# A change to a kernel

A Trainium2 kernel in Tile. Each change is traced through the code before it is run; then its result is given, and at the end why.

## The inputs

From the reference program:

~~~python
D_MODEL = 1024
BATCH = 1
SEQ = 512
DEPTH = 1
LRU_WIDTH = D_MODEL // 4
LRU_BLOCKS = 4
LRU_BLOCK_W = LRU_WIDTH // LRU_BLOCKS
LRU_CONV = 4
LRU_C = 8.0
GLA_HEADS = 4
GLA_DV = (D_MODEL // 4) // GLA_HEADS
GLA_DK = GLA_DV // 2
GLA_GATE_RANK = 16
GLA_TAU = 16.0
GLA_CHUNK = 64
MOBA_HEADS = 8
MOBA_DH = (D_MODEL // 2) // MOBA_HEADS
MOBA_BLOCK = 256
MOBA_TOPK = 3
MOBA_Q_CHUNK = 128
REL_BUCKETS = 32
REL_MAX_DIST = 128
D_FF = -(-8 * D_MODEL // (3 * 256)) * 256
GLA_QK_W = GLA_HEADS * GLA_DK
GLA_V_W = GLA_HEADS * GLA_DV
MOBA_W = MOBA_HEADS * MOBA_DH
D_MIX = LRU_WIDTH + GLA_V_W + MOBA_W
IN_SPLITS = (LRU_WIDTH, LRU_WIDTH, GLA_QK_W, GLA_QK_W, GLA_V_W, GLA_GATE_RANK, GLA_V_W, MOBA_W, MOBA_W, MOBA_W)
D_IN = sum(IN_SPLITS)
RMS_EPS = 1e-6
NEG_INF = -1e30
kernel_name = "hymba_rglru_gla_moba_sandwich"
_drawn_inputs = setup_inputs
def setup_inputs(seed: int = 0) -> dict:
    key = jax.random.key(seed)
    ks = jax.random.split(key, 24)
    f32 = jnp.float32
    L = DEPTH
    def nrm(k, shape, scale):
        return jax.random.normal(k, shape, f32) * scale
    u = jax.random.uniform(ks[12], (L, LRU_WIDTH), f32, 0.9, 0.999) ** (1.0 / LRU_C)
    return {
        'x': nrm(ks[0], (BATCH, SEQ, D_MODEL), 1.0),
        'pre_mix_norm': 1.0 + nrm(ks[1], (L, D_MODEL), 0.02),
        'post_mix_norm': 1.0 + nrm(ks[2], (L, D_MODEL), 0.02),
        'pre_ffn_norm': 1.0 + nrm(ks[3], (L, D_MODEL), 0.02),
        'post_ffn_norm': 1.0 + nrm(ks[4], (L, D_MODEL), 0.02),
        'w_in': nrm(ks[5], (L, D_MODEL, D_IN), D_MODEL ** -0.5),
        'w_out': nrm(ks[6], (L, D_MIX, D_MODEL), D_MIX ** -0.5),
        'lru_conv_w': nrm(ks[7], (L, LRU_CONV, LRU_WIDTH), LRU_CONV ** -0.5),
        'lru_conv_b': nrm(ks[8], (L, LRU_WIDTH), 0.01),
        'lru_wa': nrm(ks[9], (L, LRU_BLOCKS, LRU_BLOCK_W, LRU_BLOCK_W), LRU_BLOCK_W ** -0.5),
        'lru_ba': nrm(ks[10], (L, LRU_WIDTH), 0.01),
        'lru_wx': nrm(ks[11], (L, LRU_BLOCKS, LRU_BLOCK_W, LRU_BLOCK_W), LRU_BLOCK_W ** -0.5),
        'lru_bx': nrm(ks[13], (L, LRU_WIDTH), 0.01),
        'lru_lambda': jnp.log(u) - jnp.log1p(-u),
        'gla_gate_w2': nrm(ks[14], (L, GLA_GATE_RANK, GLA_QK_W), GLA_GATE_RANK ** -0.5),
        'gla_gate_b': nrm(ks[15], (L, GLA_QK_W), 0.01),
        'gla_norm': 1.0 + nrm(ks[16], (L, GLA_V_W), 0.02),
        'rel_bias': nrm(ks[17], (REL_BUCKETS, MOBA_HEADS), 0.2),
        'w_ffn_gate': nrm(ks[18], (L, D_MODEL, D_FF), D_MODEL ** -0.5),
        'w_ffn_up': nrm(ks[19], (L, D_MODEL, D_FF), D_MODEL ** -0.5),
        'w_ffn_down': nrm(ks[20], (L, D_FF, D_MODEL), D_FF ** -0.5),
    }
def setup_inputs(seed=0):
    import zlib
    import numpy as np
    out = dict(_drawn_inputs(seed))
    spreads = {}
    factors = {'post_mix_norm': 3.405,
     'pre_ffn_norm': 3.634,
     'post_ffn_norm': 17.602,
     'lru_ba': 64.0,
     'lru_bx': 64.0,
     'gla_gate_b': 8.0,
     'gla_norm': 4.248,
     'lru_conv_b': 4.052,
     'rel_bias': 3.23}
    for name, (base, spread) in spreads.items():
        noise = np.random.default_rng([zlib.crc32(name.encode()), seed]).standard_normal(out[name].shape)
        drawn = base * np.exp(spread * noise) if base else spread * noise
        out[name] = __import__('jax').numpy.asarray(drawn.astype(out[name].dtype))
    for name, factor in factors.items():
        out[name] = (out[name] * factor).astype(out[name].dtype)
    return out
~~~

## The kernel

This version passes the check below. Parts that the changes do not touch are left out, as marked.

~~~python
from contextlib import ExitStack
import numpy as np
import concourse.bass as bass
import concourse.tile as tile
from concourse import mybir
from concourse._compat import with_exitstack
from concourse.masks import make_identity
F32 = mybir.dt.float32
F32R = mybir.dt.float32r
AF = mybir.ActivationFunctionType
ALU = mybir.AluOpType
AX = mybir.AxisListType
PSUM = bass.MemoryType.PSUM
DRAM = bass.MemoryType.DRAM
S = 512
D = 1024
DC = D // 128
NT = S // 128
DFF = 2816
NF = DFF // 128
EPS = 1e-6
NEG = -1e30
HEADS = 8
BUCKETS = 32
REL_MAX = 128
ZW = 383
WARM = (19, 0)
LRU_D = 8.7
LRU_E = 1.6
GLA_D = 3.9
GLA_0 = 1.0
LATE_LO = True
LOADS = (1, 2, 2, 4)
START = "S0 R0 C00 C01 T01 D0 B1 R1 T00 H00 W1 L00 C11 C10 M00 H01 T11 L01 S2 T10 R2 H10 L10 H11 M01 M10 L11 M11 C20 T20 C21 W2 B3 T21 H20 R3 L20 M02 H21 M12 M20 C30 T30 H30 C31 L21 M21 M22 L30 T31 M30 H31 L31 M31 M32"
Z_D = 11.2
QK_D = 0.0
ENG = {mybir.EngineType.PE}
FINE_ATT = True
FINE_LRU = True
SM_D = 2.9
NEXT_D = 0.3
PT_D = 2.1
PT_0 = 3.2
KV_A = 4.2
KV_B = 0.0
ON_D = 1.8
GLR_D = 3.9
KET_D = 5.3
LRU_S = 2.9
LRU_0 = 4.3
QB = 1
QKB = 2
SPR_D = 0.3
def bucket_starts():
    n = np.arange(S)
    nf = np.maximum(n, 1).astype(np.float32)
    half = BUCKETS // 2
    large = half + (np.log(nf / np.float32(half)) / np.float32(np.log(REL_MAX / half))
                    * np.float32(BUCKETS - half)).astype(np.int32)
    b = np.where(n < half, n, np.minimum(large, BUCKETS - 1))
    return [int(np.searchsorted(b, i)) for i in range(BUCKETS)] + [S]
class Weave:
    def __init__(self):
        self.now = 0.0
        self.side = []
    def add(self, gen, delay=0.0):
        self.side.append([self.now + delay, gen, None])
# ... lines 68 to 81 left out
    def main(self, dur, fn):
        fn()
        self.now += dur
        self.run()
    def drain(self, idle=0.3):
        while self.side:
            self.now += idle
            self.run()
@with_exitstack
def tile_hybrid_layer(ctx: ExitStack, tc: tile.TileContext,
                      x, pre_mix_norm, post_mix_norm, pre_ffn_norm, post_ffn_norm, w_in, w_out,
                      conv_w, conv_b, wa, ba, wx, bx, lam, gate_w2, gate_b, gla_norm, rel_bias,
                      w_gate, w_up, w_down, out):
    nc = tc.nc
    V = nc.vector
    pool = lambda **k: ctx.enter_context(tc.tile_pool(**k))
    const = pool(name="const", bufs=1)
    wraw = pool(name="wraw", bufs=4)
    whl = pool(name="whl", bufs=4)
    small = pool(name="small", bufs=8)
    psum = pool(name="psum", bufs=4, space=PSUM)
    dram = pool(name="dram", bufs=1, space=DRAM)
    W = Weave()
    w_in, w_out, w_gate, w_up, w_down = (w[0] for w in (w_in, w_out, w_gate, w_up, w_down))
    def bank(tag):
        return psum.tile([128, 512], F32, name=tag, tag=tag)
    def split_psum(ph, hi, lo, scale=None):
        if scale is None:
            nc.scalar.activation(hi, ph, AF.Copy)
            V.tensor_tensor(out=lo, in0=ph, in1=hi.bitcast(F32), op=ALU.subtract)
        else:
            nc.scalar.activation(hi, ph, AF.Copy, scale=scale)
            V.scalar_tensor_tensor(out=lo, in0=ph, scalar=scale, in1=hi.bitcast(F32),
                                   op0=ALU.mult, op1=ALU.subtract)
    def split_sbuf(t, hi, lo, eng=None):
        nc.scalar.activation(hi, t, AF.Copy)
        (eng or V).tensor_tensor(out=lo, in0=t, in1=hi.bitcast(F32), op=ALU.subtract)
    def col_chunk(w, c0, nch, col, width):
        return w[c0 * 128:(c0 + nch) * 128, col:col + width].rearrange("(c p) n -> p c n", p=128)
    chunks = []
    def add(key, src, late=False):
        chunks.append((key, src, late))
    def add_cols(key, w, col, width=256, cuts=(4, 4)):
        c0 = 0
        for i, n in enumerate(cuts):
            add((key, i), col_chunk(w, c0, n, col, width))
            c0 += n
    GV_CUTS = (3, 3, 2)
    MV_CUTS = (2, 2, 2, 2)
    add_cols("gv", w_in, 768, 272, GV_CUTS)
    add_cols("lru_x", w_in, 0)
    add_cols("gqk", w_in, 512)
    add_cols("mq0", w_in, 1296)
    add_cols("mk0", w_in, 1808)
    add_cols("mv", w_in, 2320, 512, MV_CUTS)
    add_cols("mq1", w_in, 1552)
    add_cols("mk1", w_in, 2064)
    add_cols("lru_g", w_in, 256)
    add_cols("g_out", w_in, 1040)
    KORD = [4, 5, 0, 1, 2, 3, 6, 7]
    for i, k in enumerate(KORD):
        add(("wo", k), w_out[k * 128:(k + 1) * 128, :], i >= 4)
    for f in range(0, NF, 2):
        add_cols(("gate", f), w_gate, f * 128)
        add_cols(("up", f), w_up, f * 128)
    for f in range(NF):
        add(("down", f), w_down[f * 128:(f + 1) * 128, :])
    where = {c[0]: i for i, c in enumerate(chunks)}
    ready = {}
    state = dict(fine=True, load=0, split=0, ahead=0)
    late = {}
    def pump_load(n):
        while state["load"] < min(n, len(chunks)):
            key, src, _ = chunks[state["load"]]
            t = wraw.tile([128, 1024], F32, name="wraw")
            if len(src.shape) == 3:
                w = src.shape[1] * src.shape[2]
                dst = t[:, :w].rearrange("p (c n) -> p c n", c=src.shape[1])
            else:
                w = src.shape[1]
                dst = t[:, :w]
            nc.sync.dma_start(dst, src)
            ready[key] = (t, w, src.shape)
            state["load"] += 1
    def pump_split(n, eng=None):
        while state["split"] < min(n, len(chunks)):
            key, src, lt = chunks[state["split"]]
            if lt and "pool" not in late:
                break
            pump_load(state["split"] + 1)
            t, w, shp = ready[key]
            p = late["pool"] if lt else whl
            hi = p.tile([128, 1024], F32R, name="whi")
            lo = p.tile([128, 1024], F32R, name="wlo")
            for c in (slice(0, w // 2), slice(w // 2, w)) if state["fine"] else (slice(0, w),):
                split_sbuf(t[:, c], hi[:, c], lo[:, c], eng)
            if len(shp) == 3:
                hi, lo = (q[:, :w].rearrange("p (c n) -> p c n", c=shp[1]) for q in (hi, lo))
            ready[key] = (hi, lo)
            state["split"] += 1
    def get(key, ahead=None):
        i = where[key]
        ahead = state["ahead"] if ahead is None else ahead
        pump_split(i + 1)
        pump_load(i + 5)
        pump_split(i + 1 + ahead)
        return ready[key]
    mixp = tc.alloc_tile_pool(name="mixp", bufs=1, side="left")
    mixH = mixp.tile([128, 8, S], F32R, name="mixH")
    mixL = mixp.tile([128, 8, S], F32R, name="mixL")
    htp = tc.alloc_tile_pool(name="htp", bufs=1, side="left")
    hH = htp.tile([128, DC, S], F32R, name="hH")
    hL = htp.tile([128, DC, S], F32R, name="hL")
    sp = tc.alloc_tile_pool(name="startp", bufs=2, side="right")
    def rstd_of(ss, n, width):
        v = small.tile([128, 16], F32, name="rs")
        V.tensor_scalar(out=v[:, :n], in0=ss, scalar1=1.0 / width, scalar2=EPS, op0=ALU.mult, op1=ALU.add)
        o = small.tile([128, 16], F32, name="rstd")
        nc.gpsimd.tensor_tensor(out=o[:, :n], in0=v[:, :n], in1=mhalf[:, :n], op=ALU.pow)
        return o
    def square(t, pl, cs=slice(0, D)):
        junk = pl.tile([128, D], F32, name="nh")
        ss = small.tile([128, 1], F32, name="ss")
        nc.scalar.activation(junk[:, cs], xt[t][:, cs], AF.Square, accum_out=ss)
        return ss
    def transpose_half(t, h, dst_hi, dst_lo, half):
        p = bank("at")
        for c in range(4):
            cc = half * 4 + c
            nc.tensor.transpose(p[:, c * 128:(c + 1) * 128], h[:, cc * 128:(cc + 1) * 128], ident)
        pv = p.rearrange("p (c n) -> p c n", c=4)
        sl = (slice(None), slice(half * 4, half * 4 + 4), slice(t * 128, (t + 1) * 128))
        split_psum(pv, dst_hi[sl], dst_lo[sl])
    def post_norm(pl, po, xtile, g, dst=None):
        ss = small.tile([128, 2], F32, name="ss2")
        rs = small.tile([128, 2], F32, name="rs2")
        y = []
        for half in range(2):
            cs = slice(half * 512, (half + 1) * 512)
            junk = pl.tile([128, 512], F32, name="pj")
            nc.scalar.activation(junk, po[half], AF.Square, accum_out=ss[:, half:half + 1])
            if half == 0:
                V.tensor_scalar(out=ss[:, 0:1], in0=ss[:, 0:1], scalar1=EPS * D, scalar2=None, op0=ALU.add)
            else:
                V.tensor_scalar(out=rs[:, 0:1], in0=ss[:, 1:2], scalar1=ss[:, 0:1], scalar2=1.0 / D,
                                op0=ALU.add, op1=ALU.mult)
                nc.gpsimd.tensor_tensor(out=rs[:, 1:2], in0=rs[:, 0:1], in1=mhalf[:, :1], op=ALU.pow)
            yy = pl.tile([128, 512], F32, name="py")
            V.tensor_tensor(out=yy, in0=po[half], in1=g[:, cs], op=ALU.mult)
            y.append(yy)
        for half in range(2):
            cs = slice(half * 512, (half + 1) * 512)
            V.scalar_tensor_tensor(out=xtile[:, cs], in0=y[half], scalar=rs[:, 1:2], in1=xtile[:, cs],
                                   op0=ALU.mult, op1=ALU.add)
            if dst is not None:
                nc.sync.dma_start(dst[:, cs], xtile[:, cs])
    def mm3(ps, lh, ll, rh, rl, start, stop):
        nc.tensor.matmul(ps, lhsT=lh, rhs=rh, start=start, stop=False)
        nc.tensor.matmul(ps, lhsT=lh, rhs=rl, start=False, stop=False)
        nc.tensor.matmul(ps, lhsT=ll, rhs=rh, start=False, stop=stop)
    def unit_fm(ps, key, rh, rl, i, j, c, tok=slice(0, S)):
        hi, lo = get((key, i))
        cs = slice(j * 128, (j + 1) * 128)
        cc = 4 * i + c
        mm3(ps[j][:, tok], hi[:, c, cs], lo[:, c, cs], rh[:, cc, tok], rl[:, cc, tok], cc == 0, cc == DC - 1)
    def part_fm(ps, key, rh, rl, i, tok=slice(0, S), js=(0, 1)):
        for j in js:
            for c in range(4):
                W.main(0.645 * (tok.stop - tok.start) / S, lambda: unit_fm(ps, key, rh, rl, i, j, c, tok))
    def proj_fm(key):
        ps = [bank("mm") for _ in range(2)]
        for i in range(2):
            part_fm(ps, key, hH, hL, i)
        return ps
    def part_tm(o, key, width, cuts, t, i, late_lo=False):
        ts = slice(t * 128, (t + 1) * 128)
        c0 = sum(cuts[:i])
        def one(c, k):
            hi, lo = get((key, i))
            cc = c0 + c
            lhs, rhs = ((hH, hi), (hH, lo), (hL, hi))[k]
            nc.tensor.matmul(o, lhsT=lhs[:, cc, ts], rhs=rhs[:, c, :], start=cc == 0 and k == 0,
                             stop=cc == DC - 1 and k == 2)
        if late_lo:
            for k in range(3):
                for c in range(cuts[i]):
                    W.main(0.215 * width / S, lambda: one(c, k))
        else:
            for c in range(cuts[i]):
                def unit():
                    for k in range(3):
                        one(c, k)
                W.main(0.645 * width / S, unit)
    def proj_tm(key, width, cuts):
        ps = [bank("mm") for _ in range(NT)]
        for i in range(len(cuts)):
            for t in range(NT):
                part_tm(ps[t][:, :width], key, width, cuts, t, i)
        return ps
    HALVES = (slice(0, S // 2), slice(S // 2, S))
    xt = [sp.tile([128, D], F32, name=f"x{t}", bufs=1) for t in range(NT)]
    gsb = sp.tile([128, D], F32, name="gsb", bufs=1)
# ... lines 284 to 288 left out
    ident = const.tile([128, 128], F32)
    make_identity(nc, ident)
    mhalf = const.tile([128, 16], F32)
    nc.gpsimd.memset(mhalf, -0.5)
    NV = 19
    vcol = const.tile([128, NV], F32)
    vecs = {}
    def vec(name, j):
        c = vecs[name] + j
        return vcol[:, c:c + 1]
    pe_order = ctx.enter_context(tc.manual_schedule(engines=ENG))
    with tc.manual_schedule():
# ... lines 301 to 305 left out
        h = [sp.tile([128, D], F32, name=f"h{t}", bufs=1) for t in range(NT)]
        sums, rstd, tp, gv = {}, {}, {}, [bank("mm") for _ in range(NT)]
        def sq_act(t):
            sums[t] = square(t, sp)
        def sq_dve(t):
            junk = sp.tile([128, D], F32, name="nh")
            sums[t] = small.tile([128, 1], F32, name="ss")
            V.tensor_tensor_reduce(out=junk, in0=xt[t], in1=xt[t], op0=ALU.mult, op1=ALU.add,
                                   scale=1.0, scalar=0.0, accum_out=sums[t])
        def sq_both(t):
            a = square(t, sp, slice(0, D // 2))
            junk = sp.tile([128, D], F32, name="nh")
            b = small.tile([128, 1], F32, name="ss")
            cs = slice(D // 2, D)
            V.tensor_tensor_reduce(out=junk[:, cs], in0=xt[t][:, cs], in1=xt[t][:, cs], op0=ALU.mult, op1=ALU.add,
                                   scale=1.0, scalar=EPS * D, accum_out=b)
            sums[t] = (a, b)
        def rs(t):
            if isinstance(sums[t], tuple):
                a, b = sums[t]
                v = small.tile([128, 1], F32, name="ss")
                V.tensor_scalar(out=v, in0=a, scalar1=b, scalar2=1.0 / D, op0=ALU.add, op1=ALU.mult)
                rstd[t] = small.tile([128, 16], F32, name="rstd")
                nc.gpsimd.tensor_tensor(out=rstd[t][:, :1], in0=v, in1=mhalf[:, :1], op=ALU.pow)
            else:
                rstd[t] = rstd_of(sums[t], 1, D)
        def scale(t, half):
            cs = slice(half * 512, (half + 1) * 512)
            V.scalar_tensor_tensor(out=h[t][:, cs], in0=xt[t][:, cs], scalar=rstd[t][:, 0:1], in1=gsb[:, cs],
                                   op0=ALU.mult, op1=ALU.mult)
        def flip(t, half):
            p = tp[t, half] = bank("at")
            for c in range(4):
                cc = half * 4 + c
                nc.tensor.transpose(p[:, c * 128:(c + 1) * 128], h[t][:, cc * 128:(cc + 1) * 128], ident)
        def part(t, half):
            sl = (slice(None), slice(half * 4, half * 4 + 4), slice(t * 128, (t + 1) * 128))
            return tp[t, half].rearrange("p (c n) -> p c n", c=4), hH[sl], hL[sl]
        def hi(t, half):
            p, a, b = part(t, half)
            nc.scalar.activation(a, p, AF.Copy)
        def lo(t, half):
            p, a, b = part(t, half)
            V.tensor_tensor(out=b, in0=p, in1=a.bitcast(F32), op=ALU.subtract)
        def wsplit(i, eng):
            pump_split(i + 1, eng)
        def mm(t, i):
            part_tm(gv[t][:, :272], "gv", 272, GV_CUTS, t, i, LATE_LO)
        ops = dict(B=sq_both, S=sq_act, Q=sq_dve, R=rs, C=scale, T=flip, H=hi, L=lo, M=mm,
                   W=lambda i: wsplit(i, nc.gpsimd), D=lambda i: wsplit(i, V))
        for step in START.split():
            ops[step[0]](*(int(c) for c in step[1:]))
        state["ahead"] = 2
        state["fine"] = FINE_LRU
    sp.release()
    qkp = tc.alloc_tile_pool(name="qkp", bufs=1, side="right")
    kz = [qkp.tile([128, 2, S], F32R, name=f"kz{j}") for j in range(2)]
    vrow = const.tile([NV, 128], F32)
    r = 0
    for name, src, n in (("conv_w", conv_w, 8), ("conv_b", conv_b, 2), ("ba", ba, 2), ("bx", bx, 2),
                         ("lam", lam, 2), ("gate_b", gate_b, 1), ("gla_norm", gla_norm, 2)):
        if name == "conv_w":
            src = src[0].rearrange("w (a b) -> (w a) b", b=128)
        else:
            src = src.rearrange("o (a b) -> (o a) b", b=128)
        nc.sync.dma_start(vrow[r:r + n, :], src)
        vecs[name] = r
        r += n
    bdw = {}
    for nm, w in (("wa", wa), ("wx", wx)):
        t = htp.tile([128, 2, 128], F32, name=f"bd_{nm}")
        V.memset(t, 0.0)
        for half in range(2):
            nc.sync.dma_start(t[half * 64:(half + 1) * 64, :, half * 64:(half + 1) * 64],
                                w[0].rearrange("(j e) i o -> e i j o", e=2)[half])
        bdw[nm] = t
    gw2 = htp.tile([16, 128], F32, name="gw2")
    nc.sync.dma_start(gw2, gate_w2[0])
    pv = bank("at")
    nc.tensor.transpose(pv[:, :NV], vrow, ident[:NV, :NV])
    V.tensor_copy(vcol, pv[:, :NV])
    gp = tc.alloc_tile_pool(name="gp", bufs=1, side="right")
    def tg(shape=(128, S)):
        t = gp.tile([128, S + 3], F32, name="g", tag="g", bufs=10)
        if len(shape) == 3:
            return t[:, :shape[1] * shape[2]].rearrange("p (a b) -> p a b", a=shape[1])
        return t[:shape[0], :shape[1]]
    lamv = vcol[:, vecs["lam"]:vecs["lam"] + 2]
    sc = htp.tile([128, 16], F32, name="sc")
    e, z, z2, acc, m, w8, w4 = (sc[:, 2 * i:2 * i + 2] for i in range(7))
    lru_h = []
    ket = gp.tile([128, NT, 2, 128], F32, name="ket")
    vtok = gp.tile([128, NT, 256], F32, name="vtok")
    glr = gp.tile([128, NT, 16], F32, name="glr")
    rmask = htp.tile([128, 8, 64], F32, name="rmask")
    amask = htp.tile([128, 128], F32, name="amask")
    def softplus_lam():
        V.tensor_scalar(out=z, in0=lamv, scalar1=-1.0, scalar2=None, op0=ALU.mult)
        V.tensor_scalar(out=m, in0=z, scalar1=0.0, scalar2=None, op0=ALU.max)
        V.tensor_tensor(out=z, in0=lamv, in1=z, op=ALU.max)
        nc.scalar.activation(e, z, AF.Exp, scale=-1.0)
        V.tensor_scalar(out=z, in0=e, scalar1=2.0, scalar2=None, op0=ALU.add)
        V.reciprocal(z, z)
        V.tensor_tensor(out=z, in0=z, in1=e, op=ALU.mult)
        V.tensor_tensor(out=z2, in0=z, in1=z, op=ALU.mult)
        V.tensor_scalar(out=acc, in0=z2, scalar1=1.0 / 15, scalar2=1.0 / 13, op0=ALU.mult, op1=ALU.add)
        for d in (11, 9, 7, 5, 3, 1):
            V.tensor_tensor(out=acc, in0=acc, in1=z2, op=ALU.mult)
            V.tensor_scalar(out=acc, in0=acc, scalar1=1.0 / d, scalar2=None, op0=ALU.add)
        V.tensor_tensor(out=acc, in0=acc, in1=z, op=ALU.mult)
        V.scalar_tensor_tensor(out=m, in0=acc, scalar=2.0, in1=m, op0=ALU.mult, op1=ALU.add)
        V.tensor_scalar(out=w8, in0=m, scalar1=-8.0, scalar2=None, op0=ALU.mult)
        V.tensor_scalar(out=w4, in0=m, scalar1=4.0, scalar2=None, op0=ALU.mult)
    def lru_gen(ps):
        xcs, rs, us, las, lts = [], [], [], [], []
# ... lines 421 to 453 left out
        for j in range(2):
# ... lines 455 to 458 left out
            hh = mixp.tile([128, S], F32, name=f"lruh{j}")
# ... lines 460 to 463 left out
    def gla_gen():
# ... lines 465 to 474 left out
        V.tensor_scalar(out=gm, in0=pz, scalar1=vec("gate_b", 0), scalar2=0.0, op0=ALU.add, op1=ALU.min)
        nc.scalar.activation(ga, ga, AF.Exp, scale=-1.0)
        nc.scalar.activation(ga, ga, AF.Ln, bias=1.0)
        V.tensor_tensor(out=gm, in0=gm, in1=ga, op=ALU.subtract)
        V.tensor_tensor_scan(out=cum, data0=rmask.rearrange("p a b -> p (a b)"), data1=gm, initial=0.0,
                             op0=ALU.mult, op1=ALU.add)
# ... lines 481 to 484 left out
        V.tensor_tensor(out=e3.rearrange("p (a b) -> p a b", b=64),
                        in0=cum3[:, :, 63:64].to_broadcast([128, 8, 64]), in1=cum3, op=ALU.subtract)
# ... lines 487 to 489 left out
        ps = got["gqk"]
        qd, kd, ke = tg(), tg(), tg()
        V.tensor_tensor(out=ke, in0=ps[1], in1=e3, op=ALU.mult)
        V.scalar_tensor_tensor(out=qd, in0=ps[0], scalar=32.0 ** -0.5, in1=e1, op0=ALU.mult, op1=ALU.mult)
        V.tensor_tensor(out=kd, in0=ps[1], in1=e2, op=ALU.mult)
        qdz = gp.tile([128, NT, 4, 128], F32, name="qdz")
# ... lines 496 to 505 left out
        stt = gp.tile([128, 8, 256], F32, name="stt")
# ... lines 507 to 524 left out
        on = gp.tile([128, NT, 256], F32, name="on")
        for t in range(NT):
# ... lines 527 to 546 left out
            sq = gp.tile([128, 256], F32, name="sq", bufs=2)
            nc.scalar.activation(sq, po[:, :256], AF.Square)
            ss = small.tile([128, 4], F32, name="ss4")
# ... lines 550 to 556 left out
        for j in range(2):
# ... lines 558 to 560 left out
            y = mixp.tile([128, S], F32, name=f"ygla{j}")
# ... lines 562 to 573 left out
    relT = htp.tile([HEADS, BUCKETS], F32, name="relT")
    nc.sync.dma_start(relT, rel_bias.rearrange("b h -> h b"))
    rel31 = htp.tile([128, HEADS], F32, name="rel31")
# ... lines 577 to 579 left out
    brev = htp.tile([HEADS, ZW], F32, name="brev")
    nc.gpsimd.memset(brev[:, 256:ZW], -NEG)
    for b in range(BUCKETS):
        lo, hi = starts[b], min(starts[b + 1], 256)
# ... lines 584 to 586 left out
    bscr = dram.tile([HEADS, 128, ZW], F32, name="bscr")
    nc.gpsimd.dma_start(bscr, brev[:, None, :].to_broadcast([HEADS, 128, ZW]))
    def half(e):
        return slice(64 * e, 64 * e + 64)
    def cross_gen(dst, srcs):
        for e in range(2):
            nc.sync.dma_start(dst[half(1 - e), e, :].bitcast(F32), srcs[e].bitcast(F32))
        yield 0.0, 0.0
    def evac_q(ps):
        o = []
        for j in range(2):
            qs = qkp.tile([128, 2, S], F32R, name="qs", bufs=QKB)
            lo = qkp.tile([128, S], F32R, name="ql", bufs=QB)
# ... lines 600 to 607 left out
    def evac_k(ps):
        o = []
        for j in range(2):
            ks = qkp.tile([128, 2, S], F32R, name="ks", bufs=QKB)
            for e in range(2):
                nc.scalar.activation(ks[half(e), e, :], ps[j][half(e), :], AF.Copy)
            for e in range(2):
                V.tensor_tensor(out=kz[j][half(e), e, :], in0=ps[j][half(e), :],
                                in1=ks[half(e), e, :].bitcast(F32), op=ALU.subtract)
            W.add(cross_gen(ks, [ks[half(e), e, :] for e in range(2)]), SPR_D)
            o.append((ks, kz[j]))
        return o
# ... lines 620 to 633 left out
    ap = tc.alloc_tile_pool(name="ap", bufs=1, side="right")
    v2 = ap.tile([128, NT, HEADS, 128], F32R, name="v2")
# ... lines 636 to 638 left out
    def load_trev(h):
        t = ap.tile([128, S], F32, name="trev", bufs=2)
        nc.gpsimd.tensor_copy(t[:, 0:256], rel31[:, h:h + 1].to_broadcast([128, 256]))
        nc.gpsimd.dma_start(t[:, 256:512], bass.AP(tensor=bscr.tensor, offset=bscr.offset + h * 128 * ZW + 127,
                                                   ap=[[ZW - 1, 128], [1, 256]]))
        trev[h] = t
    cur = {}
    done = set()
    def att_gen(h):
# ... lines 648 to 655 left out
        T = trev.pop(h)
        P = []
        rsum = small.tile([128, 4], F32, name="rsum")
        rr = small.tile([128, 4], F32, name="rr")
        for t in range(NT):
# ... lines 661 to 665 left out
            pt = ap.tile([128, n], F32, name=f"P{t}", bufs=2)
            mx = small.tile([128, 1], F32, name="mx")
# ... lines 668 to 676 left out
        po = bank("at")
        prev = None
        def av(kt, hi, lo):
            n = S - 128 * kt
            o = po[:, kt * 128:]
            nc.tensor.matmul(o, lhsT=v2[:, kt, h, :], rhs=hi[:, :n], start=kt == 0, stop=False)
            nc.tensor.matmul(o, lhsT=v2[:, kt, h, :], rhs=lo[:, :n], start=False, stop=kt == NT - 1)
            return 2 * n / 2400.0
        for kt in range(NT):
# ... lines 686 to 690 left out
            hi = ap.tile([128, S], F32R, name="ph", bufs=3)
            lo = ap.tile([128, S], F32R, name="pl", bufs=3)
# ... lines 693 to 696 left out
            prev = (kt, hi, lo)
            yield d, PT_D if kt else PT_0
        d = av(*prev)
        if e == 0:
            cur["yt"] = ap.tile([128, S], F32, name="yt", bufs=2)
        yt = cur["yt"]
        ol = ap.tile([64, S], F32, name="ol", bufs=1)
        nc.scalar.activation(ol, po[64:128, :], AF.Copy)
        V.tensor_tensor(out=yt[es, :], in0=po[0:64, :], in1=ol, op=ALU.add)
        if e == 1:
            split_sbuf(yt, mixH[:, 4 + h // 2, :], mixL[:, 4 + h // 2, :])
        done.add(h)
        yield d, 0.0
    def set_qk():
        qk[1] = list(zip(q1, k1))
        yield 0.0, 0.0
    load_trev(0)
    state["fine"] = FINE_ATT
    W.add(att_gen(0), 0.5)
    q1 = evac_q(proj_fm("mq1"))
    k1 = evac_k(proj_fm("mk1"))
    W.add(set_qk(), SPR_D + 0.5)
    def gate_mix(ps, func, other, j0):
        for j in range(2):
            gl = ap.tile([128, S], F32, name="gl", bufs=1)
            nc.scalar.activation(gl, ps[j], func)
            V.tensor_tensor(out=gl, in0=gl, in1=other[j], op=ALU.mult)
            split_sbuf(gl, mixH[:, j0 + j, :], mixL[:, j0 + j, :])
    gate_mix(proj_fm("lru_g"), AF.Gelu_apprx_tanh, lru_h, 0)
    gate_mix(proj_fm("g_out"), AF.Silu, ygla, 2)
    htp.release()
    late["pool"] = tc.alloc_tile_pool(name="wlate", bufs=4, side="left")
    po = {}
    def wo_unit(t, i):
        k = KORD[i]
        while k >= 4 and not {2 * (k - 4), 2 * (k - 4) + 1} <= done:
            W.now += 0.3
            W.run()
        ts = slice(t * 128, (t + 1) * 128)
        hi, lo = get(("wo", k))
        for half in range(2):
            cs = slice(half * 512, (half + 1) * 512)
            W.main(0.645, lambda: mm3(po[t][half], mixH[:, k, ts], mixL[:, k, ts], hi[:, cs], lo[:, cs],
                                      i == 0, i == 7))
    for t in range(2):
        po[t] = [bank("mm"), bank("mm")]
        for i in range(6):
            wo_unit(t, i)
    W.drain()
    ap.release()
    qkp.release()
    gains = tc.alloc_tile_pool(name="gains", bufs=2, side="right")
    g2 = gains.tile([128, D], F32, name="gain")
    nc.sync.dma_start(g2, post_mix_norm.broadcast_to([128, D]))
    xres = tc.alloc_tile_pool(name="xres", bufs=1, side="right")
    xt = []
    for t in range(NT):
        a = xres.tile([128, D], F32, name=f"xr{t}")
        nc.sync.dma_start(a, x[0, t * 128:(t + 1) * 128])
        xt.append(a)
    h2p = tc.alloc_tile_pool(name="h2p", bufs=1, side="right")
    h2H = h2p.tile([128, DC, S], F32R, name="h2H")
    h2L = h2p.tile([128, DC, S], F32R, name="h2L")
    np_ = tc.alloc_tile_pool(name="np", bufs=2, side="right")
    g3 = gains.tile([128, D], F32, name="gain")
    nc.sync.dma_start(g3, pre_ffn_norm.broadcast_to([128, D]))
    hn = {}
    def tr(t):
        for half in range(2):
            transpose_half(t, hn[t], h2H, h2L, half)
    def norms(t):
        post_norm(np_, po[t], xt[t], g2)
        rs = rstd_of(square(t, np_), 1, D)
        hn[t] = np_.tile([128, D], F32, name="hn")
        V.scalar_tensor_tensor(out=hn[t], in0=xt[t], scalar=rs[:, 0:1], in1=g3, op0=ALU.mult, op1=ALU.mult)
    for t in range(2):
        for i in range(6, 8):
            wo_unit(t, i)
        norms(t)
    for t in range(2, NT):
        po[t] = [bank("mm"), bank("mm")]
        for i in range(8):
            if i == 4 and t == 2:
                tr(0)
            if i == 7 and t == 2:
                tr(1)
            if i == 7 and t == 3:
                tr(2)
            wo_unit(t, i)
        norms(t)
    pss0 = {nm: [bank(tag), bank(tag)] for nm, tag in (("gate", "mm"), ("up", "at"))}
    for tok in HALVES:
        for nm in ("gate", "up"):
            for i in range(2):
                if tok is HALVES[0] and nm == "up" and i == 1:
                    tr(NT - 1)
                part_fm(pss0[nm], (nm, 0), h2H, h2L, i, tok)
    np_.release()
    late["pool"].release()
    mixp.release()
    state["fine"] = False
    g4 = gains.tile([128, D], F32, name="gain")
    nc.sync.dma_start(g4, post_ffn_norm.broadcast_to([128, D]))
    atp = tc.alloc_tile_pool(name="atp", bufs=1, side="left")
    aH = atp.tile([128, NF, S], F32R, name="aH")
    aL = atp.tile([128, NF, S], F32R, name="aL")
    fp = tc.alloc_tile_pool(name="fp", bufs=2, side="left")
    for f in range(0, NF, 2):
        pss = pss0
        if f:
            pss = {nm: [bank(tag), bank(tag)] for nm, tag in (("gate", "mm"), ("up", "at"))}
            for nm in ("gate", "up"):
                for i in range(2):
                    part_fm(pss[nm], (nm, f), h2H, h2L, i)
        for j in range(2):
            sg = fp.tile([128, S], F32, name="sg")
            nc.scalar.activation(sg, pss["gate"][j], AF.Silu)
            V.tensor_tensor(out=sg, in0=pss["up"][j], in1=sg, op=ALU.mult)
            split_sbuf(sg, aH[:, f + j, :], aL[:, f + j, :])
    fp.release()
    h2p.release()
    op = tc.alloc_tile_pool(name="op", bufs=2, side="right")
    po = [[bank(tg_), bank(tg_)] for tg_ in ("mm", "mm", "at", "at")]
    LAST = 4
    def down(f, t, halves=(0, 1)):
        hi, lo = get(("down", f))
        ts = slice(t * 128, (t + 1) * 128)
        for half in halves:
            cs = slice(half * 512, (half + 1) * 512)
            mm3(po[t][half], aH[:, f, ts], aL[:, f, ts], hi[:, cs], lo[:, cs], f == 0, f == NF - 1)
    for f in range(NF - LAST):
        for t in range(NT):
            down(f, t)
    for t in range(NT):
        for fs in ((NF - LAST, NF - 1), (NF - 1, NF)) if t == 0 else ((NF - LAST, NF),):
            for half in range(2):
                for f in range(*fs):
                    down(f, t, (half,))
        post_norm(op, po[t], xt[t], g4, out[0, t * 128:(t + 1) * 128])
    op.release()
    xres.release()
    gains.release()
    atp.release()
_INS = ['x', 'pre_mix_norm', 'post_mix_norm', 'pre_ffn_norm', 'post_ffn_norm', 'w_in', 'w_out',
        'lru_conv_w', 'lru_conv_b', 'lru_wa', 'lru_ba', 'lru_wx', 'lru_bx', 'lru_lambda',
        'gla_gate_w2', 'gla_gate_b', 'gla_norm', 'rel_bias', 'w_ffn_gate', 'w_ffn_up', 'w_ffn_down']
_OUTS = [((1, 512, 1024), 'float32')]
def kernel(**inputs):
    import concourse.bacc as _bacc
    from concourse.bass_utils import run_bass_kernel_spmd as _run
    nc = _bacc.Bacc("TRN2", target_bir_lowering=False, num_devices=1)
    arrays, args = {}, []
    for name in _INS:
        a = np.ascontiguousarray(inputs[name])
        arrays[f"in_{name}_dram"] = a
        args.append(nc.dram_tensor(f"in_{name}_dram", a.shape, mybir.dt.from_np(a.dtype),
                                   kind="ExternalInput").ap())
    for i, (shape, dtype) in enumerate(_OUTS):
        args.append(nc.dram_tensor(f"out_{i}_dram", shape, mybir.dt.from_np(np.dtype(dtype)),
                                   kind="ExternalOutput").ap())
    with tile.TileContext(nc) as tc:
        tile_hybrid_layer(tc, *args)
    r = _run(nc, [arrays], core_ids=[0])
    return r.results[0]["out_0_dram"]
~~~

## The check

Each version is built for the chip and then run in the instruction-level simulator with its race detector on. The run must end, and the outputs must be finite and agree with the reference within bounds. A version can fail by a data race, a semaphore race, a deadlock, NaN or inf, wrong values, a read of memory that it has not written, or a refusal by the build. The simulator fills memory that was never written with NaN and refuses most reads of bytes that still belong to an earlier tile. Tile gives a tile its slot at its first write; tiles of one tag take their slots in the order in which the code first writes them, while other ready work may be reordered; a deadlock over slots is found when the kernel is built. The race detector takes semaphore waits and drains, with what follows from them, as order. Queue order serves between TensorE's matmuls and transposes, except in the row-tile case below; on another engine it does not order a compute instruction's write after an earlier compute instruction's read, whatever the distance. It also counts as data races, when nothing orders them, two engines on one PSUM bank and 32-partition quadrant, reads included; two matmuls from different row tiles of one tiling mode into one bank and quadrant; and two Pool instructions in which different Q7 cores both read or both write the same 16 partitions, the cores being counted from each operand's start partition. A wait on an engine's compute instruction covers its earlier compute instructions. Most reads of SBUF or PSUM bytes last written under another tensor's name are refused, padding included.

## Change 1, to the kernel above

~~~diff
--- before.py
+++ after.py
@@ -141,11 +141,8 @@
     KORD = [4, 5, 0, 1, 2, 3, 6, 7]
     for i, k in enumerate(KORD):
         add(("wo", k), w_out[k * 128:(k + 1) * 128, :], i >= 4)
-    for f in range(0, NF, 2):
-        add_cols(("gate", f), w_gate, f * 128)
-        add_cols(("up", f), w_up, f * 128)
-    for f in range(NF):
-        add(("down", f), w_down[f * 128:(f + 1) * 128, :])
+    add_cols(("gate", 0), w_gate, 0)
+    add_cols(("up", 0), w_up, 0)
     where = {c[0]: i for i, c in enumerate(chunks)}
     ready = {}
     state = dict(fine=True, load=0, split=0, ahead=0)
@@ -204,7 +201,7 @@
         ss = small.tile([128, 1], F32, name="ss")
         nc.scalar.activation(junk[:, cs], xt[t][:, cs], AF.Square, accum_out=ss)
         return ss
-    def transpose_half(t, h, dst_hi, dst_lo, half):
+    def transpose_half(t, h, dst_hi, dst_lo, dst, half):
         p = bank("at")
         for c in range(4):
             cc = half * 4 + c
@@ -212,13 +209,14 @@
         pv = p.rearrange("p (c n) -> p c n", c=4)
         sl = (slice(None), slice(half * 4, half * 4 + 4), slice(t * 128, (t + 1) * 128))
         split_psum(pv, dst_hi[sl], dst_lo[sl])
-    def post_norm(pl, po, xtile, g, dst=None):
+        nc.scalar.activation(dst[sl], pv, AF.Copy)
+    def post_norm(pl, po, xtile, g, dst=None, junk_of=None):
         ss = small.tile([128, 2], F32, name="ss2")
         rs = small.tile([128, 2], F32, name="rs2")
         y = []
         for half in range(2):
             cs = slice(half * 512, (half + 1) * 512)
-            junk = pl.tile([128, 512], F32, name="pj")
+            junk = junk_of() if junk_of else pl.tile([128, 512], F32, name="pj")
             nc.scalar.activation(junk, po[half], AF.Square, accum_out=ss[:, half:half + 1])
             if half == 0:
                 V.tensor_scalar(out=ss[:, 0:1], in0=ss[:, 0:1], scalar1=EPS * D, scalar2=None, op0=ALU.add)
@@ -360,7 +358,7 @@
     sp.release()
     qkp = tc.alloc_tile_pool(name="qkp", bufs=1, side="right")
     kz = [qkp.tile([128, 2, S], F32R, name=f"kz{j}") for j in range(2)]
-    vrow = const.tile([NV, 128], F32)
+    vrow = htp.tile([NV, 128], F32, name="vrow")
     r = 0
     for name, src, n in (("conv_w", conv_w, 8), ("conv_b", conv_b, 2), ("ba", ba, 2), ("bx", bx, 2),
                          ("lam", lam, 2), ("gate_b", gate_b, 1), ("gla_norm", gla_norm, 2)):
@@ -745,29 +743,34 @@
     W.drain()
     ap.release()
     qkp.release()
+    h2p = tc.alloc_tile_pool(name="h2p", bufs=1, side="right")
+    h2H = h2p.tile([128, DC, S], F32R, name="h2H")
+    h2L = h2p.tile([128, DC, S], F32R, name="h2L")
+    h2fp = tc.alloc_tile_pool(name="h2fp", bufs=1, side="right")
+    h2f = h2fp.tile([128, DC, S], F32, name="h2f")
     gains = tc.alloc_tile_pool(name="gains", bufs=2, side="right")
     g2 = gains.tile([128, D], F32, name="gain")
     nc.sync.dma_start(g2, post_mix_norm.broadcast_to([128, D]))
     xres = tc.alloc_tile_pool(name="xres", bufs=1, side="right")
+    x1d = dram.tile([S, D], F32, name="x1d")
     xt = []
     for t in range(NT):
         a = xres.tile([128, D], F32, name=f"xr{t}")
         nc.sync.dma_start(a, x[0, t * 128:(t + 1) * 128])
         xt.append(a)
-    h2p = tc.alloc_tile_pool(name="h2p", bufs=1, side="right")
-    h2H = h2p.tile([128, DC, S], F32R, name="h2H")
-    h2L = h2p.tile([128, DC, S], F32R, name="h2L")
     np_ = tc.alloc_tile_pool(name="np", bufs=2, side="right")
     g3 = gains.tile([128, D], F32, name="gain")
     nc.sync.dma_start(g3, pre_ffn_norm.broadcast_to([128, D]))
     hn = {}
     def tr(t):
         for half in range(2):
-            transpose_half(t, hn[t], h2H, h2L, half)
+            transpose_half(t, hn[t], h2H, h2L, h2f, half)
     def norms(t):
-        post_norm(np_, po[t], xt[t], g2)
-        rs = rstd_of(square(t, np_), 1, D)
+        post_norm(np_, po[t], xt[t], g2, x1d[t * 128:(t + 1) * 128], lambda: bank("at"))
         hn[t] = np_.tile([128, D], F32, name="hn")
+        ss = small.tile([128, 1], F32, name="ss")
+        nc.scalar.activation(hn[t], xt[t], AF.Square, accum_out=ss)
+        rs = rstd_of(ss, 1, D)
         V.scalar_tensor_tensor(out=hn[t], in0=xt[t], scalar=rs[:, 0:1], in1=g3, op0=ALU.mult, op1=ALU.mult)
     for t in range(2):
         for i in range(6, 8):
@@ -784,6 +787,67 @@
                 tr(2)
             wo_unit(t, i)
         norms(t)
+    late["pool"].release()
+    mixp.release()
+    ringp = tc.alloc_tile_pool(name="ringp", bufs=2, side="left")
+    rawp = tc.alloc_tile_pool(name="rawp", bufs=2, side="left")
+    sump = tc.alloc_tile_pool(name="sump", bufs=3, side="left")
+    ttp = tc.alloc_tile_pool(name="ttp", bufs=1, side="left")
+    tH = ttp.tile([128, 3, 4, 256], F32R, name="tH")
+    tL = ttp.tile([128, 3, 4, 256], F32R, name="tL")
+    BLK = {"A11": (0, 0), "A12": (1, 0), "A21": (0, 1), "A22": (1, 1)}
+    LORD = ("A11", "A12", "A21", "A22")
+    UORD = ("A11", "A12", "S2", "S1", "S3", "S4", "A22")
+    NP = NF // 2 - 1
+    NU = NP * len(UORD)
+    RING = 6
+    src, unit = {}, {}
+    def load_blk(q, name):
+        if q >= NP:
+            return
+        r = 4 * q + LORD.index(name)
+        k, j = BLK[name]
+        t = (wraw if r % RING < 4 else rawp).tile([128, 1024], F32, name="wraw")
+        t = t.rearrange("p (m c n) -> p m c n", m=2, c=4)
+        col = (2 * (q + 1) + j) * 128
+        for m, w in enumerate((w_gate, w_up)):
+            nc.sync.dma_start(t[:, m], w[k * 512:(k + 1) * 512, col:col + 128].rearrange("(c p) n -> p c n", p=128))
+        src[q, name] = t
+    SUMS = {"S1": ("A21", "A22", ALU.add), "S2": ("S1", "A11", ALU.subtract),
+            "S3": ("A11", "A21", ALU.subtract), "S4": ("A12", "S2", ALU.subtract)}
+    def sum_blk(q, name):
+        a, b, op = SUMS[name]
+        t = sump.tile([128, 1024], F32, name="sum").rearrange("p (m c n) -> p m c n", m=2, c=4)
+        V.tensor_tensor(out=t, in0=src[q, a], in1=src[q, b], op=op)
+        src[q, name] = t
+    def sums(u):
+        q, i = divmod(u, len(UORD))
+        if q >= NP:
+            return
+        if i == 1:
+            load_blk(q + 1, "A11")
+            load_blk(q + 1, "A12")
+        for name in {1: ("S1",), 2: ("S2",), 4: ("S3",), 5: ("S4",)}.get(i, ()):
+            sum_blk(q, name)
+        if i == 4:
+            load_blk(q + 1, "A21")
+        if i == 5:
+            load_blk(q + 1, "A22")
+    def unit_hi(u):
+        if u >= NU:
+            return
+        p = ringp if u % RING < 2 else whl
+        hi, lo = (p.tile([128, 1024], F32R, name=n).rearrange("p (m c n) -> p m c n", m=2, c=4)
+                  for n in ("whi", "wlo"))
+        q, i = divmod(u, len(UORD))
+        nc.scalar.activation(hi, src[q, UORD[i]], AF.Copy)
+        unit[u] = (hi, lo)
+    def unit_lo(u):
+        if u >= NU:
+            return
+        q, i = divmod(u, len(UORD))
+        hi, lo = unit[u]
+        V.tensor_tensor(out=lo, in0=src[q, UORD[i]], in1=hi.bitcast(F32), op=ALU.subtract)
     pss0 = {nm: [bank(tag), bank(tag)] for nm, tag in (("gate", "mm"), ("up", "at"))}
     for tok in HALVES:
         for nm in ("gate", "up"):
@@ -791,42 +855,149 @@
                 if tok is HALVES[0] and nm == "up" and i == 1:
                     tr(NT - 1)
                 part_fm(pss0[nm], (nm, 0), h2H, h2L, i, tok)
-    np_.release()
-    late["pool"].release()
-    mixp.release()
+        if tok is HALVES[0]:
+            np_.release()
+            xres.release()
+            gains.release()
+            atp = tc.alloc_tile_pool(name="atp", bufs=1, side="left")
+            aF = atp.tile([128, NF, S], F32, name="aF")
+            for name in LORD:
+                load_blk(0, name)
+            for u in range(2):
+                sums(u)
+                unit_hi(u)
+                unit_lo(u)
+            B11, B12, B21, B22 = (h2f[:, 4 * k:4 * k + 4, tk] for k in range(2) for tk in HALVES)
+            T1, T2, T3, T4 = B12, B22, B11, B21
+            tsub = lambda o, a, b: V.tensor_tensor(out=o, in0=a, in1=b, op=ALU.subtract)
+            tsub(T1, B12, B11)
+            tsub(T2, B22, T1)
+            split_sbuf(T2, tH[:, 1], tL[:, 1])
+            split_sbuf(T1, tH[:, 0], tL[:, 0])
+            tsub(T3, T2, B11)
+            split_sbuf(T3, tH[:, 2], tL[:, 2])
+            tsub(T4, B21, T2)
+    t4 = (slice(None), slice(0, 4), HALVES[1])
+    split_sbuf(T4, h2H[t4], h2L[t4])
+    h2fp.release()
+    fp = tc.alloc_tile_pool(name="fp", bufs=3, side="left")
+    def gated(f, gate, up):
+        sg = fp.tile([128, 2, S], F32, name="gu")[:, 0]
+        nc.scalar.activation(sg, gate, AF.Silu)
+        V.tensor_tensor(out=aF[:, f], in0=up, in1=sg, op=ALU.mult)
+    for j in range(2):
+        gated(j, pss0["gate"][j], pss0["up"][j])
     state["fine"] = False
-    g4 = gains.tile([128, D], F32, name="gain")
-    nc.sync.dma_start(g4, post_ffn_norm.broadcast_to([128, D]))
-    atp = tc.alloc_tile_pool(name="atp", bufs=1, side="left")
-    aH = atp.tile([128, NF, S], F32R, name="aH")
-    aL = atp.tile([128, NF, S], F32R, name="aL")
-    fp = tc.alloc_tile_pool(name="fp", bufs=2, side="left")
-    for f in range(0, NF, 2):
-        pss = pss0
-        if f:
-            pss = {nm: [bank(tag), bank(tag)] for nm, tag in (("gate", "mm"), ("up", "at"))}
-            for nm in ("gate", "up"):
-                for i in range(2):
-                    part_fm(pss[nm], (nm, f), h2H, h2L, i)
-        for j in range(2):
-            sg = fp.tile([128, S], F32, name="sg")
-            nc.scalar.activation(sg, pss["gate"][j], AF.Silu)
-            V.tensor_tensor(out=sg, in0=pss["up"][j], in1=sg, op=ALU.mult)
-            split_sbuf(sg, aH[:, f + j, :], aL[:, f + j, :])
+    for u in range(2, 5):
+        sums(u)
+        unit_hi(u)
+        unit_lo(u)
+    sums(5)
+    def states(k, tok):
+        sl = (slice(None), slice(4 * k, 4 * k + 4), HALVES[tok])
+        return h2H[sl], h2L[sl]
+    RHS = {"A11": states(0, 0), "A12": states(1, 0), "S2": (tH[:, 1], tL[:, 1]), "S1": (tH[:, 0], tL[:, 0]),
+           "S3": (tH[:, 2], tL[:, 2]), "S4": states(1, 1), "A22": states(0, 1)}
+    def product(o, u, first):
+        hi, lo = unit[u]
+        rh, rl = RHS[UORD[u % len(UORD)]]
+        for m in range(2):
+            ps = o[:, m * 256:(m + 1) * 256]
+            for c in range(4):
+                for k, (a, b) in enumerate(((hi, rh), (hi, rl), (lo, rh))):
+                    nc.tensor.matmul(ps, lhsT=a[:, m, c], rhs=b[:, c], start=first and m == c == k == 0,
+                                     stop=c == 3 and k == 2, skip_group_check=True)
+    cur = {}
+    def pair(t):
+        return t.rearrange("p (m n) -> p m n", m=2)
+    def copied(o):
+        t = fp.tile([128, 512], F32, name="cp")
+        nc.scalar.activation(t, o, AF.Copy)
+        return pair(t)
+    def plus(o, a, b):
+        V.tensor_tensor(out=o, in0=pair(a), in1=b, op=ALU.add)
+    def post(u):
+        q, i = divmod(u, len(UORD))
+        if q < 0:
+            return
+        c = cur[q]
+        f = 2 * (q + 1)
+        h0, h1 = HALVES
+        if i == 0:
+            c["p1"] = copied(c["A"])
+        elif i == 1:
+            c["g1"] = fp.tile([128, 2, S], F32, name="gu")
+            plus(c["g1"][:, :, h0], c["B"], c["p1"])
+        elif i == 2:
+            c["u2"] = copied(c["A"])
+        elif i == 3:
+            c["p5"] = copied(c["D"])
+        elif i == 4:
+            c["g2"] = fp.tile([128, 2, S], F32, name="gu")
+            plus(c["g2"][:, :, h1], c["A"], c["p5"])
+        elif i == 5:
+            plus(c["g1"][:, :, h1], c["D"], c["u2"])
+            for g, h in ((c["g2"], h1), (c["g1"], slice(0, S))):
+                nc.scalar.activation(g[:, 0, h], g[:, 0, h], AF.Silu)
+            V.tensor_tensor(out=aF[:, f], in0=c["g1"][:, 0], in1=c["g1"][:, 1], op=ALU.mult)
+            V.tensor_tensor(out=aF[:, f + 1, h1], in0=c["g2"][:, 0, h1], in1=c["g2"][:, 1, h1], op=ALU.mult)
+        else:
+            g = c["g2"][:, 0, h0]
+            nc.scalar.activation(g, c["A"][:, h0], AF.Silu)
+            V.tensor_tensor(out=aF[:, f + 1, h0], in0=c["A"][:, h1], in1=g, op=ALU.mult)
+    DOWN0 = len(chunks)
+    for f in range(NF):
+        add(("down", f), w_down[f * 128:(f + 1) * 128, :])
+        where["down", f] = DOWN0 + f
+    asp = {}
+    def split_a(n):
+        while len(asp) < min(n, NF):
+            f = len(asp)
+            hi, lo = (ringp.tile([128, 1024], F32R, name=m).rearrange("p (a n) -> p a n", a=2)
+                      for m in ("whi", "wlo"))
+            split_sbuf(aF[:, f:f + 2], hi, lo)
+            for j in range(2):
+                asp[f + j] = (hi[:, j], lo[:, j])
+    with tc.manual_schedule():
+        for u in range(NU):
+            q, i = divmod(u, len(UORD))
+            if i == 0:
+                cur[q] = dict(A=bank("mm"), B=bank("at"), D=bank("mm"))
+            product(cur[q]["ABADADA"[i]], u, i in (0, 1, 3))
+            post(u - 1)
+            unit_hi(u + 5)
+            if u:
+                unit_lo(u + 4)
+            sums(u + 6)
+            if u in (NU - 5, NU - 4, NU - 1):
+                pump_load(state["split"] + 4)
+                pump_split(state["split"] + 1)
+            if u == NU - 2:
+                split_a(2)
+        post(NU - 1)
     fp.release()
     h2p.release()
+    xres = tc.alloc_tile_pool(name="xres2", bufs=1, side="right")
+    g4 = xres.tile([128, D], F32, name="gain4")
     op = tc.alloc_tile_pool(name="op", bufs=2, side="right")
-    po = [[bank(tg_), bank(tg_)] for tg_ in ("mm", "mm", "at", "at")]
+    po = [[bank(tg_), bank(tg_)] for tg_ in ("mm", "at", "at", "mm")]
     LAST = 4
     def down(f, t, halves=(0, 1)):
         hi, lo = get(("down", f))
+        split_a(f + 3)
+        ah, al = asp[f]
         ts = slice(t * 128, (t + 1) * 128)
         for half in halves:
             cs = slice(half * 512, (half + 1) * 512)
-            mm3(po[t][half], aH[:, f, ts], aL[:, f, ts], hi[:, cs], lo[:, cs], f == 0, f == NF - 1)
+            mm3(po[t][half], ah[:, ts], al[:, ts], hi[:, cs], lo[:, cs], f == 0, f == NF - 1)
     for f in range(NF - LAST):
         for t in range(NT):
             down(f, t)
+        if f == 4:
+            nc.sync.dma_start(g4, post_ffn_norm.broadcast_to([128, D]))
+            for t in range(NT):
+                xt[t] = xres.tile([128, D], F32, name=f"xs{t}")
+                nc.sync.dma_start(xt[t], x1d[t * 128:(t + 1) * 128])
     for t in range(NT):
         for fs in ((NF - LAST, NF - 1), (NF - 1, NF)) if t == 0 else ((NF - LAST, NF),):
             for half in range(2):
@@ -835,8 +1006,11 @@
         post_norm(op, po[t], xt[t], g4, out[0, t * 128:(t + 1) * 128])
     op.release()
     xres.release()
-    gains.release()
     atp.release()
+    ttp.release()
+    sump.release()
+    rawp.release()
+    ringp.release()
 _INS = ['x', 'pre_mix_norm', 'post_mix_norm', 'pre_ffn_norm', 'post_ffn_norm', 'w_in', 'w_out',
         'lru_conv_w', 'lru_conv_b', 'lru_wa', 'lru_ba', 'lru_wx', 'lru_bx', 'lru_lambda',
         'gla_gate_w2', 'gla_gate_b', 'gla_norm', 'rel_bias', 'w_ffn_gate', 'w_ffn_up', 'w_ffn_down']
~~~

### Trace

1. Hunks in order.
- `chunks` keeps only `("gate",0)` and `("up",0)`, 4 chunks.
- `transpose_half` gains an fp32 copy to `dst`.
- `post_norm` gains `junk_of`.
- `vrow` moves from `const` to `htp`.
- `h2p` and `h2fp` are allocated before `gains`. `x1d` is a DRAM tile. The norm junk goes to `bank("at")`, and the Square writes `hn[t]`.
- New pools are `ringp`, `rawp`, `sump` and `ttp`, with helpers for loads, sums and units.
- Releases and the T sums sit between the token halves, and T4 overwrites part of `h2H`/`h2L`.
- The FFN becomes a seven-product loop with banks A, B, D and an fp32 `aF`.
- The down chunks are appended late, `split_a` splits `aF` in pairs, and `g4` and the residual are reloaded. The final releases change.

2. Is the algebra right? `BLK` gives A11=(k0,j0), A12=(k1,j0), A21=(k0,j1), A22=(k1,j1). The sums are S1=A21+A22, S2=S1-A11, S3=A11-A21, S4=A12-S2. On the states, T1=B12-B11, T2=B22-T1, T3=T2-B11=B22-B12, and T4=B21-T2. T4 has the opposite sign to Winograd's usual form, so the last product must be added. String "ABADADA" gives:
- A=P(A11), B=P(A12), A+=S2·T2, D=S1·T1, A+=S3·T3, D+=S4·B22, A+=A22·T4.
- C11=B+p1, C22=A+p5 after i=4, C12=D+u2, and C21=A after i=6 with the added sign. All four agree.

3. Are the snapshots taken at the right time? `post(u - 1)` follows `product(u)`. `p1` is copied after product 1 and before product 2 writes A. `u2` is copied after product 3, before product 4. `p5` is copied after product 4, before product 5. The `g2` sum reads A after product 5, before product 6. PE then waits for the recorded reader in each case, so each copy holds the intended sum.

4. PSUM bits: `start=first and m == c == k == 0`. In product 0 only the first matmul of m=0 clears the bank's bits. The m=1 columns then find clear bits and overwrite, as the Trainium skill's PSUM page states for disjoint columns in one bank. Product 2 has no start, finds all bits set and adds. A and D are separate tiles, and a tile is padded to a bank, so no start hits another sum.

5. In-place T values: T2 is split into `tH[:, 1]` before T3 and T4 are formed. T3 overwrites B11 only after T1 was made. T4 overwrites B21, whose state is still in `h2H`. `RHS["A22"]` is `states(0, 1)`, exactly the slice `t4` writes. Does a matmul still need the old bytes there? The second-half `part_fm` reads them, and `split_sbuf(T4, h2H[t4], h2L[t4])` comes after that loop. `h2f` is fully written, since `tr(NT - 1)` is issued inside the first half.

6. Raw ring, 6 slots (4 `wraw`, 2 `rawp`). r=0..3 go to `wraw`, 4 and 5 to `rawp`. r=6 is (1,A21) and reuses A11 of q=0, whose last read is S3. In `sums(4)` S3 precedes the load. For r=7, A21 of q=0 too is last read by S3, before that load. r=9, in `sums(8)` at u=2, reuses A22 of q=0, and `unit_lo(6)` is issued earlier in the same trip. The last are r=36..39, all in `wraw`. At u=65 `unit_lo(69)` precedes `pump_load`, so the four down loads have readers already issued.

7. Unit ring: u%6<2 uses `ringp`, others `whl`. Units 0 and 1 avoid `whl` while gate/up 0 still hold its four slots. Units 2 to 4 come after the second half. At trip u, `unit_hi(u+5)` needs the slot of u-1, already multiplied. At the end, down0 takes unit 64's slot at u=65, down1 takes 65's at u=66, and down2 takes 68's at u=69. `split_a(2)` at u=68 takes 66's ring slot. Every product concerned is already in PE order, so no cycle arises.

8. `sump` has 3 slots: S4 reuses S1. S1 is read by S2 and unit 3. Before the loop `unit_lo(3)` precedes `sums(5)`. At u=6, `unit_lo(10)` precedes `sums(12)`. `unit_hi(u+5)` always finds its sum: S2, S3 and S4 are formed by `sums(u+5)` one trip earlier, S1 by `sums(u+3)`.

9. `fp`: `gu` has 3 slots. q1's g2 reuses q0's g1, finished in `post(5)`. `cp` holds p1, u2, p5 and wraps by whole pairs. In g2, h1 is filled at i=4 and read at 5, and gate h0 is written by Silu before its read. Nothing unwritten is read.

10. "at" banks: the order is junk(0), junk(1), tr(0), tr(1), junk(2), tr(2), junk(3), up0, up1, tr(3). Each waits only for work earlier in PE order. ScalarE may write fp32 PSUM. GpSimd gets no PSUM operand. `hn[2]` waits for `tr(0)`, which is issued before `norms(2)`. The new fp32 copy and the DVE subtract share a bank, and Tile serializes same-bank pairs.

11. Space in the norm phase, bytes per partition. `wraw` 16384 and `whl` 32768. `mixp` 40960 and `wlate` 32768. `h2p` 32768, `h2fp` 16384, `gains` 8192, `xres` 16384, `np` 12288. The sum is 208896. Against about 212,800, about 3,900 remain. `const` needs 512+64+96=672, and the nine printed `small` tags 2×512+7×256=2816, so 3488 in all. About 400 remain for tags in lines left out. Moving `vrow` out saves 512 exactly here. The total cannot be closed fully, but the printed part fits.

12. Later space: left 16+8+12+24+44=104 KiB, right 48, base 48 gives 200. After `h2fp` goes and `fp` (18) comes, it is 202 KiB plus about 3.4. It fits. Release order is last-in first-out on both sides: right np, xres, gains, h2fp, h2p; left fp, atp, ttp, sump, rawp, ringp.

13. Down phase: pairs live in 2 ring slots. At f=2, `split_a(5)` reuses pair (0,1), finished. At f=18, pair (20,21) replaces (16,17), and pairs 18 and 20 both stay for the tail. `whl` holds 18..21. `po` takes 4 "mm" and 4 "at" banks.

14. Residual: `x1d` rows are stored by `post_norm` in halves, and read back at f==4 under Tile's tracking of the DRAM tile. The names `xs{t}` are written by that DMA before the final `post_norm`. Do the rebound names `src`, `sums` and `cur` break closures? The early users finished at START or `W.drain()`, so no.

15. Precision: Winograd adds a few additions to hi/lo three-product arithmetic. The growth is a small factor over fp32-like error.

16. Forecast: no fault was found. The riskiest access is T4's overwrite of `h2H`, closed by its place after the second-half `part_fm`. The remaining doubt is the about 400 bytes of step 11 and the error bound. The version is expected to pass.

Verdict before the run: it passes the check (chance of passing: 82 in 100).

### Result

The version passed the check. It also gave the right result on a Trainium2 chip.

## Why change 1 passed

A near version deadlocked:

~~~text
DeadlockException: Deadlock detected!
Tile wraw_3153 (needed by I-3154, InstDMACopy from kernel.py::814) is waiting for a slot of tag 'wraw' (without tag= or offset=, a tile's tag is its name) of pool 'rawp' (bufs=2); all of that tag's slots are held by wraw_2770, wraw_3115.
Tile sum_3151 (needed by I-3152, InstTensorTensor from kernel.py::821) is waiting for a slot of tag 'sum' (without tag= or offset=, a tile's tag is its name) of pool 'sump' (bufs=3); all of that tag's slots are held by sum_3019, sum_3051, sum_3113.
If the tiles on a line above must be live at the same time, raise bufs= for their tag or give some of them another tag.
[cut]
~~~

From that version to this one:

~~~diff
--- before.py
+++ after.py
@@ -825,5 +825,5 @@
         if q >= NP:
             return
-        if i == 0:
+        if i == 1:
             load_blk(q + 1, "A11")
             load_blk(q + 1, "A12")
@@ -966,7 +966,8 @@
             product(cur[q]["ABADADA"[i]], u, i in (0, 1, 3))
             post(u - 1)
+            unit_hi(u + 5)
+            if u:
+                unit_lo(u + 4)
             sums(u + 6)
-            unit_hi(u + 5)
-            unit_lo(u + 4 if u else 4 + NU)
             if u in (NU - 5, NU - 4, NU - 1):
                 pump_load(state["split"] + 4)
~~~

`sump` has three slots, and each pair forms S1, S2, S3 and S4 under one tag, so S4 takes S1's slot. S1's last reader is its own low part, `unit_lo` of unit 3 in the pair. In the passing loop `unit_lo(u + 4)` stands before `sums(u + 6)`. At u=6 it issues `unit_lo(10)`, which reads S1 of q=1, and then `sums(12)` forms S4.

The near version called `sums(u + 6)` first. Under `manual_schedule` the VectorE write of S4 then precedes the VectorE read that would free its slot, so neither can go. The message fits: `sum_3151` waits while `sum_3019`, `sum_3051` and `sum_3113`, likely S1, S2 and S3 of q=1, hold every slot.

`wraw_3153` follows from that. It is likely block (2, A22), r=11, in `rawp`. It needs the slot of r=5, block (1, A12), whose last reader is the blocked S4. `wraw_2770` and `wraw_3115` are then r=5 and r=10.

The first S4 was safe in both versions, because before the loop `unit_lo(3)` precedes `sums(5)`. The rule comes from the code's order and the message: with issue order fixed, a slot's last reader must be issued before the write that reuses it on the same engine.

The trace in hindsight. The forecast was right. Step 8 decided it: it names the reuse of S1's slot by S4 and the pair `unit_lo(10)` before `sums(12)` at u=6, exactly where the near version stopped. Step 6 followed the raw blocks the same way. Step 16 called T4's overwrite the riskiest access, and that order also holds. Step 11 left about 400 bytes for `small` and `const` tags in left-out lines, and step 15 only estimated the rounding. The passing build settles the space, and the simulator run and the chip run settle the accuracy for these inputs.

To carry over. When a hand-ordered loop runs its producers ahead through small rings, list each slot's last reader and check that it is issued before the write that reuses the slot, on a middle trip as well as in the prologue, which may be ordered differently.
